# A change to a kernel

A Trainium2 kernel in raw Bass. Each change is traced through the code before it is run; then its result is given, and at the end why.

## The inputs

From the reference program:

~~~python
D_MODEL = 1024
BATCH = 1
SEQ = 128
DEPTH = 1
DEC_BATCH = 1
DEC_SEQ = 256
PAST_LEN = 128
GRID_W = 64
EPS = 1e-6
GLA_HEADS = 4
GLA_DK = 64
GLA_DV = 128
GLA_GATE_RANK = 16
GLA_GATE_NORM = 16.0
GLA_CHUNK = 32
GLA_KEY_W = GLA_HEADS * GLA_DK
GLA_VAL_W = GLA_HEADS * GLA_DV
MLA_HEADS = 4
Q_LORA = 256
KV_LORA = 128
NOPE_DIM = 64
ROPE_DIM = 32
V_DIM = 128
QK_DIM = NOPE_DIM + ROPE_DIM
MLA_OUT_W = MLA_HEADS * V_DIM
ROPE_THETA = 10000.0
ATTN_BLOCK = 128
MIX_W = GLA_VAL_W + MLA_OUT_W
IN_WIDTHS = (GLA_KEY_W, GLA_KEY_W, GLA_VAL_W, GLA_VAL_W, GLA_GATE_RANK, GLA_GATE_RANK, Q_LORA, KV_LORA, ROPE_DIM)
D_IN = sum(IN_WIDTHS)
N_EXPERTS = 64
TOP_K = 8
N_GROUPS = 8
TOPK_GROUPS = 4
D_EXPERT = 256
ROUTED_SCALE = 2.5
MOE_BLOCK = 128
kernel_name = 'hybrid_gla_mla_moe_diffusion_step'
~~~

The reference program's inputs, by name, type and shape:

~~~text
x_prompt: float32 [1, 128, 1024]
x_sample: float32 [1, 256, 1024]
c: float32 [1, 1024]
state_gla_fwd: float32 [1, 1, 4, 64, 128]
state_gla_bwd: float32 [1, 1, 4, 64, 128]
cache_mla_ckv: float32 [1, 1, 128, 128]
cache_mla_krope: float32 [1, 1, 128, 32]
c_ctx: float32 [1024]
w_ada: float32 [1, 1024, 6144]
b_ada: float32 [1, 6144]
g_norm1: float32 [1, 1024]
g_norm2: float32 [1, 1024]
w_in: float32 [1, 1024, 1984]
w_gk_fwd: float32 [1, 16, 256]
b_gk_fwd: float32 [1, 256]
w_gk_bwd: float32 [1, 16, 256]
b_gk_bwd: float32 [1, 256]
g_gla_out: float32 [1, 128]
g_q_lora: float32 [1, 256]
w_uq: float32 [1, 256, 384]
g_kv_lora: float32 [1, 128]
w_ukv: float32 [1, 128, 768]
g_qk_q: float32 [1, 96]
g_qk_k: float32 [1, 96]
w_out: float32 [1, 1024, 1024]
w_router: float32 [1, 1024, 64]
b_router: float32 [1, 64]
w_exp_gate: float32 [1, 64, 1024, 256]
w_exp_up: float32 [1, 64, 1024, 256]
w_exp_down: float32 [1, 64, 256, 1024]
w_sh_gate: float32 [1, 1024, 256]
w_sh_up: float32 [1, 1024, 256]
w_sh_down: float32 [1, 256, 1024]
~~~

## The kernel

This version passes the check below. Parts that the changes do not touch are left out, as marked.

~~~python
from contextlib import ExitStack
import numpy as np
import concourse.bass as bass
from concourse import mybir
F32 = mybir.dt.float32
F32R = mybir.dt.float32r
BF16 = mybir.dt.bfloat16
I32 = mybir.dt.int32
ALU = mybir.AluOpType
ACT = mybir.ActivationFunctionType
AX = mybir.AxisListType
P = 128
D = 1024
NC = D // P
NT = 3
TOK = NT * P
# ... lines 17 to 21 left out
NE, NG, TOPG, TOPK, DE = 64, 8, 4, 8, 256
# ... lines 23 to 26 left out
SLOT = 64
QTR = 32
QPU = P // QTR
PAIR = 2 * P
WIDE = 13
PINNED = (0, 1)
FREE = NE - len(PINNED)
NMAIN = NE // 2
NOVER = 56
NUNIT = NMAIN + NOVER // 2
UNITS = NUNIT + 2
NJOB = NE + NOVER
QMAIN, QOVER = NMAIN * QPU, 2 * NOVER
GCOL = 2 * QPU + 2
def shape_constants():
    i = np.arange(P)
    ident = np.eye(P, dtype=np.float32)
    before = (i[:, None] <= i[None, :]).astype(np.float32)
    after = (i[:, None] >= i[None, :]).astype(np.float32)
    strict = (i[:, None] < i[None, :]).astype(np.float32)
    half = ROPE // 4
# ... lines 48 to 56 left out
    earlier = np.broadcast_to((np.arange(NG)[None, :] < np.arange(NG)[:, None]).reshape(1, NG * NG), (P, NG * NG))
    over = np.broadcast_to(np.arange(NOVER).astype(np.float32), (P, NOVER))
    percol = np.arange(P)[:, None]
    last = 2 * NE * TOK
    key = -np.arange(NE).astype(np.float32)
    key[list(PINNED)] = -last * np.arange(1, len(PINNED) + 1)
    minus = np.broadcast_to(key, (P, NE))
    slots = np.where(np.isin(i, PINNED), SLOT + QTR, SLOT)[:, None]
    unit, quarter = np.arange(NMAIN)[:, None], np.arange(QPU)[None, :]
    wide = (unit > 0) & (unit <= WIDE)
    first = quarter < np.where(wide, 3, 2)
    ranks = np.where(first, unit - 1, FREE - unit)
    ranks[0] = np.where(first[0], FREE, FREE + 1)
    rankof = np.broadcast_to(ranks.reshape(1, -1), (P, QMAIN))
    turned = np.array([0, 2, 1, 0])[None, :]
    within = np.where(wide, turned, quarter % 2).reshape(1, -1)
    qoff = np.broadcast_to(QTR * np.concatenate([within, (np.arange(QOVER) % 2)[None]], 1), (P, QMAIN + QOVER))
    step = np.broadcast_to(SLOT * np.arange(TOK // SLOT), (P, TOK // SLOT))
    four = np.broadcast_to(4 * np.arange(NOVER // 4), (P, NOVER // 4))
# ... lines 76 to 95 stand in the diff
for _n, _w in (("g_gla_out", GDV), ("g_q_lora", QL), ("g_kv_lora", KL), ("g_qk_q", QK), ("g_qk_k", QK), ("b_router", NE)):
    RW[_n] = (_o, _w)
# ... lines 98 to 103 left out
def build(nc, A, O):
    ctx = ExitStack()
    with ctx:
        base = (nc.sbuf_base + 63) // 64 * 64
        def at(name, off, shape, dt=F32):
            return nc.alloc_sbuf_tensor_at(name, shape, dt, offset=base + int(off * KB))
        def sem(name):
            return ctx.enter_context(nc.semaphore(name))
# ... lines 112 to 160 left out
        ident, strict, ones = (keep[:, k * P:(k + 1) * P] for k in range(3))
# ... lines 162 to 172 left out
        def sm(*shape):
            n = int(np.prod(shape))
            a = small[:, small_used[0]:small_used[0] + n]
            small_used[0] += n
            if len(shape) == 2:
                a = a.rearrange("p (a b) -> p a b", b=shape[1])
            if len(shape) == 3:
                a = a.rearrange("p (a b c) -> p a b c", b=shape[1], c=shape[2])
            return a
# ... lines 182 to 205 left out
        ps = ctx.enter_context(nc.psum_tensor("ps", [P, 8, 512], F32))
# ... lines 207 to 212 left out
        S = {n: sem(n) for n in names}
# ... lines 214 to 218 left out
        xtmp = at("xtmp", 118, [P, D])
        w_router = at("w_router", 122, [P, NC, NE])
        x1 = at("x1", 46, [P, NT, D])
# ... lines 222 to 229 stand in the diff
        sh_a = [at(f"sh_a{t}", 58 + t, [P, DE]) for t in range(NT)]
        sh_aT = [at(f"sh_aT{t}", (201, 202, 123)[t], [P, 2, P]) for t in range(NT)]
        acc = at("acc", 34, [P, NT, D])
# ... lines 233 to 235 left out
        jobs = at("jobs", 9.5, [1, NJOB + 2], I32)
# ... lines 237 to 242 left out
        xs = at("xs", 62, [P, NC, PAIR])
# ... lines 244 to 247 left out
        first_pick = at("first_pick", 193, [P, NT, P], F32R)
# ... lines 249 to 255 left out
        def lc(n):
            return late[:, LCW[n][0]:LCW[n][0] + LCW[n][1]]
# ... lines 258 to 263 stand in the diff
            n = int(np.prod(shape))
            a = rt[:, rt_used[0]:rt_used[0] + n]
# ... lines 266 to 285 left out
        pcmp = rtile(NOVER // 4)
        slots = sm(4)
# ... lines 288 to 293 stand in the diff
        ss3, v3, r3, t3 = sm(NT), sm(NT), sm(NT), sm(NT)
# ... lines 295 to 302 stand in the diff
        gu_in = [sem(f"gu_in{k}") for k in range(2)]
        dn_in = [sem(f"dn_in{k}") for k in range(2)]
# ... lines 305 to 339 left out
        SPLIT = WIDE // 2 + 1
        AFTER = (5, SPLIT, 9)
# ... lines 342 to 348 left out
        def _(sp):
# ... lines 350 to 477 left out
            n_pairs = sp.value_load(jobs[0:1, NJOB:NJOB + 1], min_val=NMAIN // 2, max_val=NUNIT // 2)
# ... lines 479 to 487 left out
        def _(pe):
            def mm(out, l, r, first, last):
                return nc.tensor.matmul(out, l, r, start=first, stop=last)
# ... lines 491 to 569 left out
            first, second = range(NC // 2), range(NC // 2, NC)
# ... lines 571 to 786 left out
            def shared_up(t, cs=range(NC)):
                if cs[0] == 0:
                    pe.wait_ge(S["shgu_in"], 32)
                    pe.wait_ge(S["wo_sb"], wo_no[f"sg{t}"] - 2)
                o = wbank(f"sg{t}")
                for c in cs:
                    last = mm(o, h2T[:, c, t * P:(t + 1) * P], w_shgu[:, :, c, :], c == 0, c == NC - 1)
                if cs[-1] == NC - 1:
                    last.then_inc(S["wo_done"], 1)
# ... lines 796 to 801 left out
            def open_rest(n):
                if rest_no[n] > 3:
                    pe.wait_ge(S["rest_taken"], rest_no[n] - 3)
                return rbank(n)
            def shared_down(t):
                pe.wait_ge(S["shd_in"], 16)
                for n in range(2):
# ... lines 809 to 811 left out
                    last.then_inc(S["rest_done"], 1)
# ... lines 813 to 844 left out
            def gate_slots(first, bank=3):
                for k in range(first == 0, 2) if isinstance(first, int) else range(2):
                    for t in range(NT):
# ... lines 848 to 853 stand in the diff
            for t in range(NT):
                for b in range(t + 1):
# ... lines 856 to 863 left out
            mm(o[0:NE, NE:NE + 2], lc("minus")[0:1], ident[0:1, 0:2], False, True).then_inc(S["misc_done"], 1)
# ... lines 865 to 867 left out
            mm(o[0:1, 0:NE].rearrange("p (u j) -> p u j", j=2), lc("percol")[0:NE],
               ownm[0:NE].rearrange("e (u q) -> e u q", q=QPU)[:, :, 0::QPU - 1], True, True).then_inc(S["misc_done"], 1)
            pe.wait_ge(S["misc_sb"], freed_no["pos"])
            for n, z in (("tabP", posp), ("tabG", weight)):
                o = open_misc(n)
                if n == "tabG":
                    pe.wait_ge(S["weight_ready"], NT)
                for t in range(NT):
                    last = nc.tensor.transpose(o[0:NE, t * P:(t + 1) * P], z[:, t, :], ident)
                last.then_inc(S["misc_done"], 1)
            pe.wait_ge(S["first_pick"], 1)
# ... lines 879 to 885 stand in the diff
                o = open_misc(n)
# ... lines 887 to 892 left out
            shared_up(2, range(3, NC))
            pe.wait_ge(S["pick_ready"], 1)
# ... lines 895 to 900 stand in the diff
                mm(o[0:1, 0:NOVER], lc("percol")[0:NE], owner[0:NE], True, True)
                mm(o[0:1, NOVER:NOVER + 1], ntile[0:NE], ones[0:NE, 0:1], True, True).then_inc(S["rest_done"], 1)
                halves = owner[0:NE].unsqueeze(2).to_broadcast([NE, NOVER, 2])
# ... lines 904 to 908 left out
                last.then_inc(S["rest_done"], 1)
                o = open_rest("overK")
                for t in range(NT):
# ... lines 912 to 942 stand in the diff
            def down(p, half, wide):
                u = 2 * p + half
                pe.wait_ge(S["ast_ready"], u + 2)
# ... lines 946 to 952 left out
            def scatter(p, half, ks, rest_rows=0):
                i = 2 * p + half
                pe.wait_ge(S["place_ready"], i + 1)
                pe.wait_ge(S["yl_done"], 2 * i + 2)
# ... lines 957 to 968 stand in the diff
                                  ys[:, z, n * 512:(n + 1) * 512], z == 0, z == 1)
                    last.then_inc(S["scat_done"], 1)
            def scaled(k, unit, opens):
                n, t = last_order[k]
                h = slice(n * 512, (n + 1) * 512)
                if opens:
                    mm(ps[:, last_bank[k], :], place[:, unit, t * P:(t + 1) * P], yhigh[:, min(t, 1), h], True, False)
                    return mm(ps[:, last_bank[k], :], place[:, unit, t * P:(t + 1) * P], ylow[:, min(t, 1), h], False, False)
                return mm(ps[:, last_bank[k], :], place[:, unit, t * P:(t + 1) * P].bitcast(F32), yscaled[:, min(t, 1), h], False, True)
            pe.sem_inc(S["turned"], 1)
# ... lines 979 to 1045 stand in the diff
            final = pe.value_load(jobs[0:1, NJOB + 1:NJOB + 2], min_val=NMAIN // 2 - 1, max_val=NUNIT // 2 - 1)
            with pe.Fori(AFTER[2], final) as p:
                pair(p, False, AFTER_TILE[2])
# ... lines 1049 to 1055 stand in the diff
                pe.wait_ge(S["place_ready"], 2 * p + 2)
                pe.wait_ge(S["low_sb"], 4)
# ... lines 1058 to 1064 stand in the diff
                down(p, 1, False)
                pe.wait_ge(S["place_ready"], 2 * p + 3)
# ... lines 1067 to 1070 left out
        def _(act):
            chain = [0]
            def own(i):
                chain[0] += 1
                i.then_inc(S["act_chain"], 1)
                act.wait_ge(S["act_chain"], chain[0])
# ... lines 1077 to 1082 left out
            def take(n, out, w=512, rowsn=P, scale=None):
                act.wait_ge(S["proj_done"], proj_no[n] + 1)
                i = pbank(n, w)[0:rowsn]
                if scale is None:
                    nc.scalar.copy(out, i).then_inc(S["proj_sb"], 1)
# ... lines 1088 to 1096 left out
            act.sem_inc(S["rn_ln"], 1)
            root(v1, t1, r1)
            for c in range(NC):
                act.wait_ge(S["xT_done"], c + 1)
                nc.scalar.copy(hT[:, c, :], ps[:, 4 + c % 4, 0:TOK]).then_inc(S["xT_sb"], 1)
            for t in range(NT):
                act.wait_ge(S["proj_done"], proj_no[f"mla{t}"] + 1)
                nc.scalar.copy(lrM[:, t], pbank(f"mla{t}")[:, 0:32].unsqueeze(1).to_broadcast([P, 4, 32])).then_inc(S["lr_sb"], 1)
                nc.scalar.copy(mla[:, t, :], pbank(f"mla{t}")[:, 32:448]).then_inc(S["proj_sb"], 1)
# ... lines 1106 to 1109 left out
            act.sem_inc(S["rn_ln"], 1)
# ... lines 1111 to 1166 left out
            def norm2(t):
                if t == 2:
                    act.wait_ge(S["x1_half"], 1)
                    nc.scalar.activation(sq3[:, 0:512], x1[:, t, 0:512], ACT.Square, accum_out=ssa).then_inc(S["sq_half"], 1)
# ... lines 1171 to 1180 left out
            def scores_take(t):
# ... lines 1182 to 1184 left out
                act.sem_inc(S["hr_sb"], 1)
            def shared_silu(t):
# ... lines 1187 to 1189 left out
                nc.scalar.activation(sh_sil[:], wbank(f"sg{t}")[:, 0:DE], ACT.Silu).then_inc(S["sh_sil_ready"], 1)
            def shared_turned(t):
                act.wait_ge(S["hr_done"], hr_no[f"sa{t}"] + 1)
                nc.scalar.copy(sh_aT[t][:].rearrange("p f j -> p (f j)"), hbank(f"sa{t}", 2 * P)).then_inc(S["hr_sb"], 1)
# ... lines 1194 to 1202 left out
            act.wait_ge(S["h21_taken"], 1)
            act.sem_inc(S["hr_sb"], 1)
# ... lines 1205 to 1210 left out
            def silu(p, half):
                u = 2 * p + half
                act.wait_ge(S["up_done"], u + 1)
                act.wait_ge(S["gated"], u + 1)
                nc.scalar.activation(sil[:], ps[:, 0, 0:DE], ACT.Silu).then_inc(S["silu_done"], 1)
            def take_turned(p, half):
# ... lines 1217 to 1219 left out
                nc.scalar.copy(ast[:].rearrange("p f s -> p (f s)"), ps[:, 3, 0:2 * P]).then_inc(S["ast_ready"], 1)
            def high_y(p, half):
                u = 2 * p + half
                act.wait_ge(S["scat_done"], 6 * u + 6)
# ... lines 1224 to 1245 stand in the diff
                take_turned(p, 0)
# ... lines 1247 to 1255 stand in the diff
            act.wait_ge(S["tables_ready"], 1)
            n_pairs = act.value_load(jobs[0:1, NJOB:NJOB + 1], min_val=NMAIN // 2, max_val=NUNIT // 2)
            final = act.value_load(jobs[0:1, NJOB + 1:NJOB + 2], min_val=NMAIN // 2 - 1, max_val=NUNIT // 2 - 1)
            with act.Fori(SPLIT, final) as p:
                pair(p)
            with act.Fori(final, n_pairs) as p:
                for half in range(2):
                    silu(p, half)
                    take_turned(p, half)
                    if half == 0:
                        for k, (n, s) in enumerate(scale_order):
                            act.wait_ge(S["scaled_sb"], k + 1)
                            nc.scalar.copy(yhigh[:, s, n * 512:(n + 1) * 512], yscaled[:, s, n * 512:(n + 1) * 512]).then_inc(S["high_sb"], 1)
        @block.vector
        def _(dve):
            V = nc.vector
            chain = [0]
            def own(i):
                chain[0] += 1
                i.then_inc(S["dve_chain"], 1)
                dve.wait_ge(S["dve_chain"], chain[0])
# ... lines 1277 to 1302 left out
            V.memset(ps[:, 0, :], 0.0).then_inc(S["bank0_zero"], 1)
# ... lines 1304 to 1308 left out
            V.tensor_scalar(v1, ss1, 1.0 / D, EPS, ALU.mult, ALU.add).then_inc(S["rn_in"], 1)
# ... lines 1310 to 1546 left out
                        V.tensor_tensor(h2[:, t, h], x1[:, t, h], mul2[s][:, h], ALU.mult).then_inc(S["xm_ready"], 1)
# ... lines 1548 to 1590 left out
                own(V.tensor_tensor(tie, tie, tc("earlier").unsqueeze(1).to_broadcast([P, n, NG * NG]), ALU.mult))
# ... lines 1592 to 1610 left out
            def weights(a, b):
# ... lines 1612 to 1617 left out
                V.scalar_tensor_tensor(weight[:, a:b], weight[:, a:b], SCALE_OUT,
                                       wsum[:, a:b].unsqueeze(2).to_broadcast([P, n, NE]), ALU.mult, ALU.mult).then_inc(S["weight_ready"], 1)
# ... lines 1620 to 1633 left out
            V.tensor_copy(h2T[:, 4:8, 2 * P:3 * P], hbank("h21").rearrange("p (c j) -> p c j", c=4)).then_inc(S["h21_taken"], 1)
# ... lines 1635 to 1638 left out
            def shared_act(t):
                dve.wait_ge(S["sh_sil_ready"], t + 1)
                V.tensor_tensor(sh_a[t][:], wbank(f"sg{t}")[:, DE:], sh_sil[:], ALU.mult).then_inc(S["wo_sb"], 1)
                dve.wait_ge(S["wo_sb"], wo_no[f"sg{t}"] + 1)
                dve.sem_inc(S["sh_a_ready"], 1)
# ... lines 1644 to 1650 left out
            V.tensor_scalar(ownm[0:NE], lc("rankof")[0:NE], rank[0:NE], None, ALU.is_equal).then_inc(S["ownm_ready"], 1)
# ... lines 1652 to 1655 left out
            dve.sem_inc(S["jobs_ready"], 1)
            off = lc("qoff").unsqueeze(1)
            dve.wait_ge(S["weight_ready"], NT)
# ... lines 1659 to 1667 left out
            V.tensor_tensor(first_pick[:].rearrange("p t (j s) -> p t j s", s=QTR),
                            slotrow[:, 0:P].rearrange("p (j s) -> p j s", s=QTR).unsqueeze(1).to_broadcast([P, NT, QPU, QTR]),
                            posq[:, :, 0:QPU].unsqueeze(3).to_broadcast([P, NT, QPU, QTR]), ALU.is_equal).then_inc(S["first_pick"], 1)
# ... lines 1671 to 1681 stand in the diff
            V.tensor_scalar(wide[0:NE], rank[0:NE], float(WIDE), float(QTR), ALU.is_lt, ALU.mult)
            own(V.tensor_scalar(narrow[0:NE], rank[0:NE], float(FREE - WIDE), float(QTR), ALU.is_ge, ALU.mult))
            own(V.scalar_tensor_tensor(cap[0:NE], wide[0:NE], lc("slots")[0:NE], narrow[0:NE], ALU.add, ALU.subtract))
            own(V.tensor_tensor(excess[0:NE], ncol[0:NE, 1:2], cap[0:NE], ALU.subtract))
            own(V.tensor_scalar(cmpc[0:NE], lc("step")[0:NE], excess[0:NE], None, ALU.is_lt))
# ... lines 1687 to 1699 left out
            def picks(p):
                cols_ = posq[:, :, bass.ds(p * 2 * QPU, 2 * QPU)] if not isinstance(p, int) else posq[:, :, p * 2 * QPU:(p + 1) * 2 * QPU]
                V.tensor_tensor(pick[:].rearrange("p t (j s) -> p t j s", s=QTR),
                                slotrow.rearrange("p (j s) -> p j s", s=QTR).unsqueeze(1).to_broadcast([P, NT, 2 * QPU, QTR]),
                                cols_.unsqueeze(3).to_broadcast([P, NT, 2 * QPU, QTR]), ALU.is_equal).then_inc(S["pick_ready"], 1)
# ... lines 1705 to 1711 stand in the diff
                V.tensor_reduce(next_slots[:, 2:4], gtmp, AX.X, ALU.add).then_inc(S["next_ready"], 1)
            dve.wait_ge(S["misc_sb"], freed_no["tabK"])
            V.tensor_tensor(pick[:, :, P:].rearrange("p t (j s) -> p t j s", s=QTR),
                            slotrow[:, P:].rearrange("p (j s) -> p j s", s=QTR).unsqueeze(1).to_broadcast([P, NT, QPU, QTR]),
# ... lines 1716 to 1726 stand in the diff
            dve.wait_ge(S["misc_sb"], freed_no["start"])
            ov = lc("over")[0:NE]
# ... lines 1729 to 1734 left out
            def take_slots(p):
                dve.wait_ge(S["next_ready"], p + 1)
                V.tensor_copy(slots, next_slots).then_inc(S["slots_done"], 1)
# ... lines 1738 to 1747 stand in the diff
                dve.wait_ge(S["turned"], u + 1)
                V.scalar_tensor_tensor(act_a[:], ps[:, 0, DE:2 * DE], gslot[:, half:half + 1], sil[:], ALU.mult, ALU.mult)\
# ... lines 1750 to 1756 stand in the diff
            dve.sem_inc(S["acc_done"], 6)
            gated(0, 0)
            def low_y(p, half):
                u = 2 * p + half
                for n in range(2):
                    dve.wait_ge(S["yh_done"], 2 * u + n + 1)
                    h = slice(n * 512, (n + 1) * 512)
                    V.tensor_tensor(ys[:, 1, h], ps[:, 1 + n, :], ys[:].bitcast(F32)[:, 0, h], ALU.subtract).then_inc(S["yl_done"], 1)
            def add_scattered(p, half):
                i = 2 * p + half
                for k in range(6):
                    dve.wait_ge(S["scat_done"], 6 * i + k + 1)
                    a = acc[:, k // 2, k % 2 * 512:(k % 2 + 1) * 512]
                    V.tensor_tensor(a, a, ps[:, 4 + (6 * half + k) % 4, :], ALU.add).then_inc(S["acc_done"], 1)
            picks(1)
            tokens(0, 1)
# ... lines 1773 to 1789 stand in the diff
                u = 2 * p + half
                dve.wait_ge(S["scat_done"], 6 * u + 6)
                for n in range(2):
                    dve.wait_ge(S["y_done"], 2 * u + n + 3)
                    h = slice(n * 512, (n + 1) * 512)
                    for s in (1, 0):
                        last = V.tensor_tensor(yscaled[:, s, h], ps[:, 1 + n, :], gt2[:, s, h], ALU.mult)
                        if half == 0:
                            last.then_inc(S["scaled_sb"], 1)
                    if half == 0:
                        dve.wait_ge(S["scaled_sb"], 2 * n + 2)
                        dve.sem_inc(S["yl_done"], 1)
                    else:
                        last.then_inc(S["yl_done"], 1)
                if half == 0:
                    for k, (n, s) in enumerate(scale_order):
                        h = slice(n * 512, (n + 1) * 512)
                        dve.wait_ge(S["high_sb"], k + 1)
                        V.tensor_tensor(ylow[:, s, h], yscaled[:, s, h], yhigh[:].bitcast(F32)[:, s, h], ALU.subtract).then_inc(S["low_sb"], 1)
            def residual(t):
# ... lines 1810 to 1827 stand in the diff
                pair(p)
            def take_rest(n):
                dve.wait_ge(S["rest_done"], rest_no[n] + 1)
                return rbank(n)
            def taken(i):
                i.then_inc(S["rest_taken"], 1)
            i = take_rest("overR")
            own(V.tensor_copy(jobs[0:1, NE:NJOB], i[0:1, 0:NOVER]))
            taken(V.tensor_scalar(pcmp[0:1], lc("four")[0:1], i[0:1, NOVER:NOVER + 1], None, ALU.is_lt))
            dve.wait_ge(S["rest_taken"], 1)
# ... lines 1838 to 1842 left out
            taken(V.scalar_tensor_tensor(posq[:, :, QMAIN:QMAIN + QOVER], i[:, 0:NT * QOVER].rearrange("p (t j) -> p t j", t=NT), -1.0,
                                         off[:, :, QMAIN:].to_broadcast([P, NT, QOVER]), ALU.add, ALU.subtract))
            V.memset(gmov[:, :, NUNIT:, :].bitcast(F32), 0.0)
            taken(gates(take_rest("overK"), NMAIN, NUNIT))
            dve.wait_ge(S["rest_taken"], 3)
            dve.sem_inc(S["tables_ready"], 1)
            def add_shared(t):
                dve.wait_ge(S["acc_done"], 12 * AFTER[t])
                for n in range(2):
                    a = acc[:, t, n * 512:(n + 1) * 512]
                    taken(V.tensor_tensor(a, a, take_rest(f"sd{t}{n}"), ALU.add))
            add_shared(0)
            for t in range(1, NT):
                with dve.Fori(AFTER[t - 1], AFTER[t]) as p:
                    pair(p)
                add_shared(t)
            n_pairs = dve.value_load(jobs[0:1, NJOB:NJOB + 1], min_val=NMAIN // 2, max_val=NUNIT // 2)
            final = dve.value_load(jobs[0:1, NJOB + 1:NJOB + 2], min_val=NMAIN // 2 - 1, max_val=NUNIT // 2 - 1)
            with dve.Fori(AFTER[2], final) as p:
                pair(p)
            with dve.Fori(final, n_pairs) as p:
                gated(p, 0)
                add_scattered(p, 0)
                places(1)
                dve.wait_ge(S["gt2_in"], 32)
                dve.wait_ge(S["acc_done"], 12 * p + 6)
                residual(0)
                scaled_y(p, 0)
                residual(1)
                gated(p, 1)
                residual(2)
                scaled_y(p, 1)
                dve.wait_ge(S["z_ready"], NT)
                for k, (n, t) in enumerate(last_order):
                    dve.wait_ge(S["scat_done"], 12 * p + 13 + k)
                    h = slice(n * 512, (n + 1) * 512)
                    V.tensor_tensor(x1[:, t, h], x1[:, t, h], ps[:, last_bank[k], :], ALU.add).then_inc(S["y_ready"], 1)
        @block.gpsimd
        def _(pool):
            G = nc.gpsimd
            pool.wait_ge(S["ada1_used"], 2 * NC)
            G.memset(modrow[:], 0.0).then_inc(S["modrow_zero"], 1)
# ... lines 1885 to 1894 left out
            pool.sem_inc(S["krope_ready"], 1)
            pool.wait_ge(S["qe_ready"], 1)
            G.memset(stateP[:], 0.0).then_inc(S["zero_ready"], 1)
# ... lines 1898 to 1904 left out
            for t in range(NT):
                pool.wait_ge(S["misc_sb"], freed_no[f"A{t}1"])
# ... lines 1907 to 1939 stand in the diff
          "g_norm2", "w_in", "w_uq", "w_ukv", "w_out", "w_router", "w_exp_down", "w_sh_gate",
          "w_sh_up", "w_sh_down")
def kernel(**inputs):
# ... lines 1943 to 1947 left out
    arrays = {n: a[n] for n in _WHOLE}
# ... lines 1949 to 1954 left out
                                                          "b_router")])[None]
    gates = _np.zeros((2, 2, 32, P), _np.float32)
# ... lines 1957 to 1964 stand in the diff
    arrays["c_late"] = _np.ascontiguousarray(_np.concatenate([part(n) for n in LATE], 1))
    arrays["c_trunk"] = _np.ascontiguousarray(_np.concatenate([part(n) for n in CW if n not in KEEP + LATE], 1))
# ... lines 1967 to 1973 left out
~~~

## The check

Each version is built for the chip and then run in the instruction-level simulator with its race detector on. The run must end, and the outputs must be finite and agree with the reference within bounds. A version can fail by a data race, a semaphore race, a deadlock, NaN or inf, wrong values, a read of memory that it has not written, or a refusal by the build. The simulator fills memory that was never written with NaN and refuses most reads of bytes that still belong to an earlier tile.

## Change 1, to the kernel above

~~~diff
--- before.py
+++ after.py
@@ -76,20 +76,22 @@
     token = np.broadcast_to((TOK - np.arange(TOK)).astype(np.float32), (P, TOK))
     mine = (i[:, None] // QTR == (np.arange(2 * QPU) % QPU)[None, :]).astype(np.float32)
     number = TOK - i[:, None] - P * np.arange(NT)[None, :]
+    fan = (i[:, None] % QTR == i[None, :] % QTR).astype(np.float32)
+    piece = (QPU * TOK + i // QTR)[:, None]
     return np.ascontiguousarray(np.concatenate(
         [ident, before, after, strict, c, s, slot, earlier, np.ones((P, P)), token, mine, number,
-         over, percol, minus, rankof, qoff, step, four, slots], 1).astype(np.float32))
+         over, percol, minus, rankof, qoff, step, four, slots, fan, piece], 1).astype(np.float32))
 CW = {}
 _o = 0
 for _n, _w in (("ident", P), ("before", P), ("after", P), ("strict", P), ("cos", 2 * ROPE), ("sin", 2 * ROPE),
                ("slot", PAIR), ("earlier", NG * NG), ("ones", P), ("token", TOK), ("mine", 2 * QPU), ("number", NT),
                ("over", NOVER), ("percol", 1), ("minus", NE), ("rankof", QMAIN), ("qoff", QMAIN + QOVER),
-               ("step", TOK // SLOT), ("four", NOVER // 4), ("slots", 1)):
+               ("step", TOK // SLOT), ("four", NOVER // 4), ("slots", 1), ("fan", P), ("piece", 1)):
     CW[_n] = (_o, _w)
     _o += _w
 CONST_W = _o
 KEEP = ("ident", "strict", "ones", "slot")
-LATE = ("token", "mine", "number", "over", "percol", "minus", "rankof", "qoff", "step", "four", "slots")
+LATE = ("token", "mine", "number", "over", "percol", "minus", "rankof", "qoff", "step", "four", "slots", "fan", "piece")
 KEEP_W, LATE_W = (sum(CW[_n][1] for _n in _k) for _k in (KEEP, LATE))
 RW = {}
 _o = 0
@@ -222,8 +224,8 @@
         sq3 = at("sq3", 186, [P, D])
         h2 = at("h2", 34, [P, NT, D])
         h2T = at("h2T", 62, [P, NC, TOK])
-        xg = at("xg", 10, [P, 2, D])
-        slot_row = at("slot_row", 9, [P, 2], I32)
+        xg = at("xg", 10, [P, 2, QPU, D // QPU])
+        piece_row = at("piece_row", 9, [P, 2, QPU], I32)
         w_shgu = at("w_shgu", 94, [P, 2, NC, DE])
         w_shd = at("w_shd", 174, [P, 2, D])
         sh_sil = at("sh_sil", 61, [P, DE])
@@ -258,6 +260,7 @@
         token, mine, number = lc("token"), lc("mine"), lc("number")
         gt2 = at("gt2", 18, [P, 2, D])
         h2_dram = nc.dram_tensor("h2_spill", [TOK, D], F32, kind="Internal").ap()
+        h2_pieces = h2_dram.rearrange("t (g d) -> (t g) d", g=QPU)
         mod_dram = nc.dram_tensor("mod_spill", [4, 2, D], F32, kind="Internal").ap()
         rt_used = [0]
         def rtile(*shape):
@@ -288,6 +291,7 @@
         gtok, gslot = slots[:, 0:2], slots[:, 2:4]
         next_slots = sm(4)
         gtmp = sm(2, 2 * QPU)
+        fanned = sm(2, QPU)
         maskb = rtb[:, 0:3 * NE].rearrange("p (t e) -> p t e", e=NE)
         strictb, onesb = rtb[:, 3 * NE:3 * NE + P], rtb[:, 3 * NE + P:3 * NE + 2 * P]
         slotsb, countb = rtb[:, 3 * NE + 2 * P:4 * NE + 2 * P], rtb[:, 4 * NE + 2 * P:]
@@ -295,8 +299,8 @@
         ssa, va = sm(1), sm(1)
         names2 = ("x1_in w_router_in shgu_in shd_in late_in x1_ready sq_done h2_ready "
                  "score_ready mask_ready cnt_sb ownm_ready owner_ready jobs_ready tables_ready sh_sil_ready sh_a_ready "
-                 "begun weight_ready h21_taken x1_half sq_half xm_ready h2_out row_ready row_taken xt_done next_ready rest_done rest_taken gt2_in scaled_sb high_sb low_sb z_ready y_ready y_out "
-                 "first_pick first_gates first_row pick_ready gtmp_ready xs_act xs_dve gates_done slots_done place_ready up_done silu_done gated "
+                 "begun weight_ready h21_taken x1_half sq_half xm_ready h2_out row_ready next_ready rest_done rest_taken gt2_in scaled_sb high_sb low_sb z_ready y_ready y_out "
+                 "first_pick first_gates first_row pick_ready gtmp_ready xs_ready fan_ready fan_done gates_done slots_done place_ready up_done silu_done gated "
                  "turned ast_ready y_done yh_done yl_done scat_done acc_done").split()
         S.update({n: sem(n) for n in names2})
         xg_in = [sem(f"xg_in{k}") for k in range(2)]
@@ -848,6 +852,11 @@
                         g = gmov[:, t, first + k, :] if isinstance(first, int) else gmov[:, t, bass.ds(first + k, 1), :].rearrange("p a b -> p (a b)")
                         last = mm(ps[:, bank, PAIR + k * GCOL:PAIR + (k + 1) * GCOL], pick[:, t, k * P:(k + 1) * P], g, t == 0, t == NT - 1)
                 last.then_inc(S["gates_done"], 1)
+            def fan_out(k, halves, bank=3):
+                pe.wait_ge(S["fan_ready"], k + 1)
+                a, b = halves[0] * QPU, (halves[-1] + 1) * QPU
+                o = ps[:, bank, PAIR + 2 * GCOL:PAIR + 2 * GCOL + 2 * QPU]
+                mm(o[:, a:b], lc("fan"), fanned.rearrange("p k q -> p (k q)")[:, a:b], True, True).then_inc(S["fan_done"], 1)
             pe.wait_ge(S["mask_ready"], 1)
             pe.wait_ge(S["late_in"], 16)
             o = open_misc("pos")
@@ -879,7 +888,9 @@
             for t in range(NT):
                 last = mm(ps[:, 1, PAIR:PAIR + GCOL], first_pick[:, t, :], gmov[:, t, 0, :], t == 0, t == NT - 1)
             last.then_inc(S["first_gates"], 1)
-            shared_up(2, range(3))
+            shared_up(2, range(1))
+            fan_out(0, range(1), 1)
+            shared_up(2, range(1, 3))
             shared_turn(0)
             pe.wait_ge(S["misc_sb"], freed_no["tabG"])
             for n, z in (("tabJ", poT), ("tabK", gaT)):
@@ -895,6 +906,7 @@
             pe.wait_ge(S["hr_sb"], hr_no["sa0"] + 1)
             gate_slots(0, 1)
             shared_turn(1)
+            fan_out(1, range(1, 2), 1)
             def over_tables():
                 pe.wait_ge(S["owner_ready"], 1)
                 o = open_rest("overR")
@@ -912,31 +924,24 @@
                     w = o[:, t * QOVER:(t + 1) * QOVER].rearrange("p (j h) -> p j h", h=2)
                     last = mm(w, gaT[0:NE, t, :], halves, True, True)
                 last.then_inc(S["rest_done"], 1)
-            def tokens_t(half, n, first=False):
-                bank = 2 if first and n else 4 + 2 * half + n
-                for c in range(4):
-                    last = nc.tensor.transpose(ps[:, bank, c * P:(c + 1) * P], xg[:, half, 4 * n + c::NC], ident)
-                last.then_inc(S["xt_done"], 1)
             def columns(wide):
                 return ((0, 32, 0), (32, 64, 0), (64, 96, 0 if wide else 1), (96, P, 1))
             def up(p, half, wide):
                 u = 2 * p + half
                 pe.wait_ge(gu_in[half], 32 * p + 32)
                 pe.wait_ge(S["gated"], u + 1)
+                pe.wait_ge(S["xs_ready"], u + 1)
                 for c in range(NC):
-                    if c == 0:
-                        pe.wait_ge(S["xs_act"], 2 * p + half + 1)
-                    if c == 4:
-                        pe.wait_ge(S["xs_dve"], 2 * p + half + 1)
                     for a, b, j in columns(wide):
                         last = mm(ps[a:b, 0, :], xs[:, c, half * P + a:half * P + b], raw_gu[half][j][:, c, :], c == 0, c == NC - 1)
                 last.then_inc(S["up_done"], 1)
-            def turn(p, half, more):
+            def turn(p, half, slots_of):
                 u = 2 * p + half
                 pe.wait_ge(S["gated"], u + 2)
                 pe.wait_ge(S["ast_ready"], u + 1)
-                if more:
-                    pe.wait_ge(S["next_ready"], p + 2)
+                if slots_of is not None:
+                    pe.wait_ge(S["next_ready"], slots_of + 2)
+                    pe.wait_ge(S["row_ready"], slots_of + 2)
                 for f in range(2):
                     last = nc.tensor.transpose(ps[:, 3, f * P:(f + 1) * P], act_a[:, f::2], ident)
                 last.then_inc(S["turned"], 1)
@@ -957,12 +962,7 @@
                 if rest_rows:
                     pe.wait_ge(S["rest_taken"], rest_rows)
                 for k in ks:
-                    if half or k > 3:
-                        pe.wait_ge(S["acc_done"], 6 * i + k - 3)
-                    elif k == 2:
-                        pe.wait_ge(S["xs_act"], 2 * p + 2)
-                    elif k == 3:
-                        pe.wait_ge(S["xs_dve"], 2 * p + 2)
+                    pe.wait_ge(S["acc_done"], 6 * i + k - 3)
                     t, n = k // 2, k % 2
                     for z in range(2):
                         last = mm(ps[:, 4 + (6 * half + k) % 4, :], place[:, 1 - half, t * P:(t + 1) * P],
@@ -979,67 +979,55 @@
             pe.sem_inc(S["y_done"], 2)
             pe.sem_inc(S["scat_done"], 6)
             pe.wait_ge(S["wo_sb"], wo_no["sg1"] + 1)
-            pe.wait_ge(xg_in[0], 16)
-            for n in range(2):
-                tokens_t(0, n, True)
             pe.wait_ge(S["hr_sb"], hr_no["sa1"] + 1)
             up(0, 0, False)
             pe.wait_ge(S["next_ready"], 1)
             shared_turn(2)
-            turn(0, 0, False)
+            turn(0, 0, None)
             pe.wait_ge(S["misc_sb"], freed_all)
-            pe.wait_ge(xg_in[1], 16)
-            for n in range(2):
-                tokens_t(1, n)
             pe.wait_ge(S["pick_ready"], 2)
             pe.wait_ge(S["ast_ready"], 2)
             gate_slots(2)
             pe.wait_ge(S["hr_sb"], len(hr))
             down(0, 0, False)
+            fan_out(2, range(2))
             up(0, 1, True)
             scatter(0, 1, range(3))
-            turn(0, 1, True)
+            turn(0, 1, 0)
             scatter(0, 1, range(3, 6))
-            for half in range(2):
-                pe.wait_ge(xg_in[half], 32)
-                for n in range(2):
-                    pe.wait_ge(S["acc_done"], 9 + 2 * half + n)
-                    tokens_t(half, n)
+            pe.wait_ge(S["pick_ready"], 3)
+            pe.wait_ge(S["ast_ready"], 3)
+            gate_slots(4)
             down(0, 1, True)
             def pair(p, wide, rest_rows=0):
-                pe.wait_ge(S["pick_ready"], p + 2)
-                pe.wait_ge(S["ast_ready"], 2 * p + 1)
-                gate_slots(2 * p + 2)
+                fan_out(p + 2, range(2))
                 up(p, 0, wide)
                 scatter(p, 0, range(3), rest_rows)
-                turn(p, 0, True)
+                turn(p, 0, p)
                 scatter(p, 0, range(3, 6))
                 down(p, 0, wide)
                 up(p, 1, wide)
                 scatter(p, 1, range(3))
-                turn(p, 1, False)
+                turn(p, 1, None)
                 scatter(p, 1, range(3, 6))
-                for half in range(2):
-                    pe.wait_ge(xg_in[half], 16 * p + 32)
-                    for n in range(2):
-                        pe.wait_ge(S["acc_done"], 12 * p + 9 + 2 * half + n)
-                        tokens_t(half, n)
+                pe.wait_ge(S["pick_ready"], p + 3)
+                pe.wait_ge(S["ast_ready"], 2 * p + 3)
+                gate_slots(2 * p + 4)
                 down(p, 1, wide)
-            def tokens_copied(p):
-                pe.wait_ge(S["xs_act"], 2 * p + 2)
-                pe.wait_ge(S["xs_dve"], 2 * p + 2)
+            def scatters_added(p):
+                pe.wait_ge(S["acc_done"], 12 * p)
             with pe.Fori(1, AFTER[0]) as p:
                 pair(p, True)
-            tokens_copied(AFTER[0])
+            scatters_added(AFTER[0])
             over_tables()
             shared_down(0)
             with pe.Fori(AFTER[0], AFTER[1]) as p:
                 pair(p, True, AFTER_TILE[0])
-            tokens_copied(AFTER[1])
+            scatters_added(AFTER[1])
             shared_down(1)
             with pe.Fori(AFTER[1], AFTER[2]) as p:
                 pair(p, False, AFTER_TILE[1])
-            tokens_copied(AFTER[2])
+            scatters_added(AFTER[2])
             shared_down(2)
             pe.wait_ge(S["tables_ready"], 1)
             n_pairs = pe.value_load(jobs[0:1, NJOB:NJOB + 1], min_val=NMAIN // 2, max_val=NUNIT // 2)
@@ -1049,7 +1037,7 @@
             with pe.Fori(final, n_pairs) as p:
                 up(p, 0, False)
                 scatter(p, 0, range(3))
-                turn(p, 0, False)
+                turn(p, 0, None)
                 scatter(p, 0, range(3, 6))
                 down(p, 0, False)
                 up(p, 1, False)
@@ -1058,7 +1046,7 @@
                 pe.wait_ge(S["acc_done"], 12 * p + 6)
                 for k in range(4):
                     scaled(k, 0, True).then_inc(S["scat_done"], 1)
-                turn(p, 1, False)
+                turn(p, 1, None)
                 scaled(4, 0, True).then_inc(S["scat_done"], 1)
                 pe.wait_ge(S["ast_ready"], 2 * p + 3)
                 scaled(5, 0, True).then_inc(S["scat_done"], 1)
@@ -1224,22 +1212,13 @@
                 for n in range(2):
                     act.wait_ge(S["y_done"], 2 * u + n + 3)
                     nc.scalar.copy(ys[:, 0, n * 512:(n + 1) * 512], ps[:, 1 + n, :]).then_inc(S["yh_done"], 1)
-            def tokens(p, half):
-                act.wait_ge(S["xt_done"], 4 * p + 2 * half + 1)
-                nc.scalar.copy(xs[:, 0:4, half * P:(half + 1) * P], ps[:, 4 + 2 * half, :].rearrange("p (c s) -> p c s", c=4))\
-                    .then_inc(S["xs_act"], 1)
             act.sem_inc(S["ast_ready"], 1)
-            tokens(0, 0)
             silu(0, 0)
             shared_turned(2)
             take_turned(0, 0)
-            tokens(0, 1)
             high_y(0, 0)
             silu(0, 1)
             take_turned(0, 1)
-            act.wait_ge(S["up_done"], 2)
-            tokens(1, 0)
-            tokens(1, 1)
             high_y(0, 1)
             def pair(p):
                 silu(p, 0)
@@ -1247,9 +1226,6 @@
                 high_y(p, 0)
                 silu(p, 1)
                 take_turned(p, 1)
-                act.wait_ge(S["up_done"], 2 * p + 2)
-                tokens(p + 1, 0)
-                tokens(p + 1, 1)
                 high_y(p, 1)
             with act.Fori(1, SPLIT) as p:
                 pair(p)
@@ -1671,11 +1647,17 @@
             i = take("tabP")
             freed(V.tensor_copy(poT[0:NE].rearrange("p t j -> p (t j)"), i[0:NE, 0:TOK]))
             dve.wait_ge(S["first_gates"], 1)
+            def piece_rows(k, halves, s, bank=3):
+                dve.wait_ge(S["fan_done"], k + 1)
+                a, b = halves[0], halves[-1] + 1
+                o = ps[:, bank, PAIR + 2 * GCOL:PAIR + 2 * GCOL + 2 * QPU].rearrange("p (k q) -> p k q", k=2)
+                V.tensor_scalar(piece_row[:, a:b], o[:, a:b], -float(QPU), lc("piece"), ALU.mult, ALU.add).then_inc(S[s], 1)
             o = ps[:, 1, PAIR:PAIR + GCOL]
-            V.tensor_scalar(slot_row[:, 0:1], o[:, 2 * QPU:2 * QPU + 1], -1.0, float(TOK), ALU.mult, ALU.add).then_inc(S["first_row"], 1)
+            V.tensor_scalar(fanned[:, 0], mine[:, 0:QPU], o[:, 2 * QPU:2 * QPU + 1], None, ALU.mult).then_inc(S["fan_ready"], 1)
             V.tensor_copy(next_slots[:, 0:1], o[:, 2 * QPU:2 * QPU + 1])
             own(V.tensor_tensor(gtmp[:, 0, :], o[:, 0:2 * QPU], mine, ALU.mult))
             V.tensor_reduce(next_slots[:, 2:3], gtmp[:, 0, :], AX.X, ALU.add)
+            piece_rows(0, range(1), "first_row", 1)
             i = take("tabG")
             freed(V.tensor_copy(gaT[0:NE].rearrange("p t j -> p (t j)"), i[0:NE, 0:TOK]))
             shared_act(0)
@@ -1705,7 +1687,8 @@
             def gate_slots(p, bank=3):
                 dve.wait_ge(S["gates_done"], p + 1)
                 o = ps[:, bank, PAIR:PAIR + 2 * GCOL].rearrange("p (k g) -> p k g", k=2)
-                V.tensor_scalar(slot_row[:].unsqueeze(2), o[:, :, 2 * QPU:2 * QPU + 1], -1.0, float(TOK), ALU.mult, ALU.add).then_inc(S["row_ready"], 1)
+                V.tensor_tensor(fanned, mine[:, 0:QPU].unsqueeze(1).to_broadcast([P, 2, QPU]),
+                                o[:, :, 2 * QPU:2 * QPU + 1].to_broadcast([P, 2, QPU]), ALU.mult).then_inc(S["fan_ready"], 1)
                 V.tensor_copy(next_slots[:, 0:2].unsqueeze(2), o[:, :, 2 * QPU:2 * QPU + 1])
                 V.tensor_tensor(gtmp, o[:, :, 0:2 * QPU], mine.unsqueeze(1).to_broadcast([P, 2, 2 * QPU]), ALU.mult).then_inc(S["gtmp_ready"], 1)
                 dve.wait_ge(S["gtmp_ready"], p + 1)
@@ -1716,11 +1699,12 @@
                             posq[:, :, QPU:2 * QPU].unsqueeze(3).to_broadcast([P, NT, QPU, QTR]), ALU.is_equal).then_inc(S["pick_ready"], 1)
             dve.wait_ge(S["gates_done"], 1)
             o = ps[:, 1, PAIR + GCOL:PAIR + 2 * GCOL]
-            V.tensor_scalar(slot_row[:, 1:2], o[:, 2 * QPU:2 * QPU + 1], -1.0, float(TOK), ALU.mult, ALU.add).then_inc(S["row_ready"], 1)
+            V.tensor_scalar(fanned[:, 1], mine[:, 0:QPU], o[:, 2 * QPU:2 * QPU + 1], None, ALU.mult).then_inc(S["fan_ready"], 1)
             V.tensor_copy(next_slots[:, 1:2], o[:, 2 * QPU:2 * QPU + 1])
             V.tensor_tensor(gtmp[:, 1, :], o[:, 0:2 * QPU], mine, ALU.mult).then_inc(S["gtmp_ready"], 1)
             dve.wait_ge(S["gtmp_ready"], 1)
             V.tensor_reduce(next_slots[:, 3:4], gtmp[:, 1, :], AX.X, ALU.add).then_inc(S["next_ready"], 1)
+            piece_rows(1, range(1, 2), "row_ready", 1)
             shared_act(2)
             i = take("start")
             freed(V.tensor_copy(base[0:NE], i[0:NE, 0:1]))
@@ -1738,10 +1722,12 @@
                 dve.wait_ge(S["slots_done"], p + 1)
             def places(k):
                 V.tensor_scalar(place[:, k, :], token, gtok[:, k:k + 1], None, ALU.is_equal).then_inc(S["place_ready"], 1)
-            def tokens(p, half, bank=None):
-                dve.wait_ge(S["xt_done"], 4 * p + 2 * half + 2)
-                V.tensor_copy(xs[:, 4:8, half * P:(half + 1) * P], ps[:, bank or 5 + 2 * half, :].rearrange("p (c s) -> p c s", c=4))\
-                    .then_inc(S["xs_dve"], 1)
+            def tokens(p, half):
+                dve.wait_ge(xg_in[half], 16 * QPU * (p + 1))
+                if not isinstance(p, int) or p:
+                    dve.wait_ge(S["up_done"], 2 * p - 1 + half)
+                V.transpose(xs[:, :, half * P:(half + 1) * P].rearrange("p c (q s) -> p q c s", s=QTR),
+                            xg[:, half].rearrange("p q (c j) -> p q c j", j=QTR)).then_inc(S["xs_ready"], 1)
             def gated(p, half):
                 u = 2 * p + half
                 dve.wait_ge(S["silu_done"], u + 1)
@@ -1750,7 +1736,7 @@
                     .then_inc(S["gated"], 1)
             dve.sem_inc(S["gated"], 1)
             take_slots(0)
-            tokens(0, 0, 2)
+            tokens(0, 0)
             dve.sem_inc(S["place_ready"], 1)
             places(0)
             dve.sem_inc(S["yl_done"], 2)
@@ -1773,17 +1759,18 @@
             gate_slots(1)
             picks(2)
             places(1)
+            piece_rows(2, range(2), "row_ready")
             low_y(0, 0)
+            tokens(1, 0)
             gated(0, 1)
             dve.wait_ge(S["hr_sb"], len(hr))
             dve.wait_ge(S["h2_out"], 16 * NT)
             for k in range(6):
                 dve.wait_ge(S["scat_done"], 6 + k + 1)
                 V.tensor_copy(acc[:, k // 2, k % 2 * 512:(k % 2 + 1) * 512], ps[:, 4 + (6 + k) % 4, :]).then_inc(S["acc_done"], 1)
-            dve.wait_ge(S["up_done"], 2)
-            tokens(1, 0)
             tokens(1, 1)
             take_slots(1)
+            gate_slots(2)
             places(0)
             low_y(0, 1)
             def scaled_y(p, half):
@@ -1810,18 +1797,18 @@
                 own(V.tensor_tensor(acc[:, t], acc[:, t], gt2[:, min(t, 1)], ALU.mult))
                 V.tensor_tensor(x1[:, t], x1[:, t], acc[:, t], ALU.add).then_inc(S["z_ready"], 1)
             def pair(p):
-                gate_slots(p + 1)
+                piece_rows(p + 2, range(2), "row_ready")
                 picks(p + 2)
                 gated(p, 0)
                 add_scattered(p, 0)
                 places(1)
                 low_y(p, 0)
+                tokens(p + 1, 0)
                 gated(p, 1)
                 add_scattered(p, 1)
-                dve.wait_ge(S["up_done"], 2 * p + 2)
-                tokens(p + 1, 0)
                 tokens(p + 1, 1)
                 take_slots(p + 1)
+                gate_slots(p + 2)
                 places(0)
                 low_y(p, 1)
             with dve.Fori(1, AFTER[0]) as p:
@@ -1907,33 +1894,30 @@
                 G.tensor_tensor(attn[:, :, :, 0], attn[:, :, :, 0], attn[:, :, :, 1], ALU.add).then_inc(S["attn_ready"], 1)
             pool.wait_ge(S["g2_act"], 1)
             gain(2)
+            def fetch(half):
+                for q in range(QPU):
+                    G.indirect_dma_start(xg[:, half, q], None, h2_pieces, bass.IndirectOffsetOnAxis(ap=piece_row[:, half, q:q + 1], axis=0),
+                                         bounds_check=QPU * TOK - 1, oob_is_err=False).then_inc(xg_in[half], 16)
             def gather(p):
+                pool.wait_ge(S["xs_ready"], 2 * p)
                 pool.wait_ge(S["row_ready"], p + 1)
-                pool.sem_inc(S["row_taken"], 1)
                 for half in range(2):
-                    G.indirect_dma_start(xg[:, half], None, h2_dram, bass.IndirectOffsetOnAxis(ap=slot_row[:, half:half + 1], axis=0),
-                                         bounds_check=TOK - 1, oob_is_err=False)\
-                        .then_inc(xg_in[half], 16)
+                    fetch(half)
             pool.wait_ge(S["h2_ready"], 1)
             G.memset(xg[:], 0.0).then_inc(S["pool_chain"], 1)
             pool.wait_ge(S["pool_chain"], NT + 5)
             pool.wait_ge(S["h2_out"], 16 * NT)
             pool.wait_ge(S["first_row"], 1)
-            G.indirect_dma_start(xg[:, 0], None, h2_dram, bass.IndirectOffsetOnAxis(ap=slot_row[:, 0:1], axis=0),
-                                 bounds_check=TOK - 1, oob_is_err=False).then_inc(xg_in[0], 16)
+            fetch(0)
             pool.sem_inc(S["begun"], 1)
             pool.wait_ge(S["row_ready"], 1)
-            pool.sem_inc(S["row_taken"], 1)
-            G.indirect_dma_start(xg[:, 1], None, h2_dram, bass.IndirectOffsetOnAxis(ap=slot_row[:, 1:2], axis=0),
-                                 bounds_check=TOK - 1, oob_is_err=False).then_inc(xg_in[1], 16)
-            with pool.Fori(0, SPLIT) as p:
-                pool.wait_ge(S["xt_done"], 4 * p + 4)
-                gather(p + 1)
+            fetch(1)
+            with pool.Fori(1, SPLIT) as p:
+                gather(p)
             pool.wait_ge(S["tables_ready"], 1)
-            final = pool.value_load(jobs[0:1, NJOB + 1:NJOB + 2], min_val=NMAIN // 2 - 1, max_val=NUNIT // 2 - 1)
-            with pool.Fori(SPLIT, final) as p:
-                pool.wait_ge(S["xt_done"], 4 * p + 4)
-                gather(p + 1)
+            n_pairs = pool.value_load(jobs[0:1, NJOB:NJOB + 1], min_val=NMAIN // 2, max_val=NUNIT // 2)
+            with pool.Fori(SPLIT, n_pairs) as p:
+                gather(p)
 _OUTS = [("y_prompt", (1, P, D)), ("y_sample", (1, 2 * P, D)), ("new_fwd", (1, 1, GH, GDK, GDV)),
          ("new_bwd", (1, 1, GH, GDK, GDV)), ("new_ckv", (1, 1, P, KL)), ("new_krope", (1, 1, P, ROPE))]
 _WHOLE = ("x_prompt", "x_sample", "state_gla_fwd", "state_gla_bwd", "cache_mla_ckv", "cache_mla_krope", "w_ada", "b_ada",
@@ -1957,8 +1941,8 @@
     gates[0, :, 0:16] = a["w_gk_fwd"][0].reshape(16, 2, P).transpose(1, 0, 2)
     gates[1, :, 16:32] = a["w_gk_bwd"][0].reshape(16, 2, P).transpose(1, 0, 2)
     arrays["c_wgk"] = gates.reshape(P, P)
-    halves = [a[n][0].reshape(NE, P, NC, 1, DE) for n in ("w_exp_gate", "w_exp_up")]
-    arrays["c_gate_up"] = _np.concatenate(halves, 3).reshape(NE, P, 2 * NC * DE)
+    halves = [a[n][0].reshape(NE, QPU, NC, QTR, DE).transpose(0, 1, 3, 2, 4)[:, :, :, :, None] for n in ("w_exp_gate", "w_exp_up")]
+    arrays["c_gate_up"] = _np.concatenate(halves, 4).reshape(NE, P, 2 * NC * DE)
     const = shape_constants()
     part = lambda n: const[:, CW[n][0]:CW[n][0] + CW[n][1]]
     arrays["c_keep"] = _np.ascontiguousarray(_np.concatenate([part(n) for n in KEEP], 1))
~~~

### Trace

1. The hunks, in order.
- Constants: `fan` [P,P] and `piece` [P,1] are added to `CW` and `LATE`.
- `xg` becomes [P,2,4,256] at 10. `slot_row` becomes `piece_row` [P,2,4] I32 at 9. New: `h2_pieces` and `fanned` [P,2,4].
- Semaphores: out go `row_taken xt_done xs_act xs_dve`; in come `xs_ready fan_ready fan_done`.
- PE: `fan_out` writes bank 1 or 3, columns 276:284. `tokens_t` is gone, `gate_slots` runs one pair earlier, `turn` also waits for `row_ready`, and scatter waits become uniform.
- ACT: `tokens` is gone.
- DVE: `piece_rows`, `fanned` writes, and `tokens` by `V.transpose`; `gate_slots(p+2)` moves to the end of `pair`.
- Pool: four piece gathers per half.
- Host: the rows of `c_gate_up` are permuted.

2. Are the gathered rows right? `fanned[i,q]` is TOK-token of row i where i//32 = q. `fan` sums the rows with i%32 = m%32, so output [m,q] belongs to slot 32q+m%32. `piece_rows` forms 4*384+m//32-4*(384-token) = 4*token+m//32. An empty slot gives at least 1536, above the bound 1535, and is skipped over memory already set by `G.memset(xg[:], 0.0)`. All values are small exact integers.

3. Does the layout match the weights? The transpose takes `xg[32b+s, q, 32c+j]` to `xs[32b+j, c, 32q+s]`, feature 256b+32c+j. The host's reshape (4,8,32) and transpose put that same row at partition 32b+j, chunk c. It stays in 32x32 blocks, the size the Trainium skill's VectorE page gives for its transpose. The values agree.

4. Space. `piece_row` takes 32 bytes at 9 and `jobs` starts at 9.5; `xg` keeps 8 KiB. `LATE_W` goes from 905 to 1034 columns, 3620 to 4136 bytes. The allocations of `late` and `small` are left out, so neither neighbour can be checked.

5. Is `xs` written over live `h2T` (62 to 74)? `tokens(0, 0)` waits for `xg_in[0]` 64. DVE has earlier passed `shared_act(2)`, which waits for `sh_sil_ready` 3, hence for the whole of `shared_up(2)`. Closed. For p = 1, halves 0 and 1 wait for `up_done` 1 and 2, the ups that read those halves; for p = 6, 11 and 12. Each equals the number of the previous up of that half.

6. Gather reuse. `gather(p)` waits for `xs_ready` 2p, after both transposes of pair p-1, and for `row_ready` p+1. `piece_rows(2)` overwrites pair 0's rows after `tokens(0,0)` and `tokens(0,1)` waited for 64 on both gather semaphores. In `pair(p)`, `piece_rows(p+2)` overwrites rows of pair p, whose `xg_in` reached 64(p+1) in `tokens(p,1)`. Each wait is the total of every DMA issued on its semaphore so far, so an early partial increment cannot satisfy it.

7. Can the start deadlock? Pair 0: `gate_slots(1)` on DVE needs `gates_done` 2, from PE `gate_slots(2)`, which needs `pick_ready` 2 and `ast_ready` 2. Both exist. `fan_out(2)` then needs `fan_ready` 3, which `gate_slots(1)` gives; `piece_rows(2)` gives `row_ready` 2, so `gather(1)` runs and `tokens(1,0)` ends. `turn(0,1,0)` gets `next_ready` 2 and `row_ready` 2. `gate_slots(4)` gets `pick_ready` 3 and `ast_ready` 3. No cycle.

8. Middle and end. At p = 5, `fan_out(7)` needs `fan_ready` 8, from DVE `gate_slots(6)` at the end of pair 4. The last `pair` is final-1 = n_pairs-2; it gives `row_ready` n_pairs, which the last `gather(n_pairs-1)` needs. PE reads gate units up to 2*n_pairs+1 = 61 at n_pairs = 30, inside `UNITS` = 62. The counts meet.

9. Scatter banks. Step 6i+k shares its bank with the step four earlier, added at `acc_done` 6i+k-3: exactly the uniform wait. `scatters_added(5)` waits for 60 = 6*9+6. These replace the removed token waits.

10. New PSUM neighbours. In `turn`, the transposes write bank 3 columns 0:256, while DVE reads gate and fan columns above 256. The waits on `next_ready` and `row_ready` keep PE off the bank during those reads. `shared_turn(2)` into the shared banks follows `next_ready` 1; `piece_rows(1)` precedes `shared_act(2)` on DVE, and no `sh_a_ready` 3 exists before that. The wait inside `shared_turn` is left out.

11. Is `fan_out` kept off the bank too? DVE on bank 1:
`V.tensor_scalar(fanned[:, 0], ...).then_inc(S["fan_ready"], 1)`
`V.tensor_copy(next_slots[:, 0:1], o[:, 2 * QPU:2 * QPU + 1])`
`own(V.tensor_tensor(gtmp[:, 0, :], o[:, 0:2 * QPU], mine, ALU.mult))`.
The increment is on the first instruction; the next two still read bank 1. PE waits only with `pe.wait_ge(S["fan_ready"], k + 1)` and then writes bank 1, columns 276:280, in all four quadrants. No later wait stands between. The columns (256:275 read, 276:284 written) are disjoint, so no byte is wrong by address. The Trainium skill's PSUM page, however, says a TensorE write and a VectorE access to one bank and quadrant at the same time are a collision even at disjoint columns, and that guarding is by bank and quadrant.

12. Does anything else order them at k = 0? PE runs one `shared_up(2, range(1))` chunk before the wait; this only takes time. At k = 1 the same holds: `fanned[:, 1]` increments, then the `next_slots` copy and the `gtmp` product read bank 1 while PE, after `shared_turn(1)`, may already sit at `fan_ready` 2. If so, the matmul starts beside the copy.

13. In the loops, `gate_slots(p+2)` on DVE increments `fan_ready` first, then reads bank 3 twice. Within one loop PE has only `down(p, 1, wide)` before `fan_out(p+3)`. DVE must first finish the last scatter addition, the 1024-element transpose and `take_slots`, so PE may be the one waiting. `next_ready`, which covers both reads, is awaited only later, in `turn(p, 0, p)`. The pair is unordered on most trips.

14. Is it harmless because the earlier code had such pairs? The old `turn` waited for `next_ready` although it touches other columns than the gates, and the printed scatter, silu and gated exchanges all complete before another engine enters the bank. No printed line closes the new pair.

15. Weighing. Arithmetic, counts and buffer reuse hold. The unordered pair is PE's fan matmul against DVE's gate reads, first in bank 1 and then in bank 3 on most pairs. It is met at k = 0 if the check orders by semaphores, and very plausibly at k = 1 if it needs actual overlap. Less certain is the unseen room after `late` and `small`. The forecast is a PSUM bank conflict; the doubt is whether the detector flags disjoint columns of one bank.

Verdict before the run: it fails with a data race (chance of passing: 41 in 100).

### Result

The version failed with a data race.

~~~text
PsumBankConflict: PSUM bank conflict (core 0): PE WRITE(ps) and the earlier DVE READ(ps) both use PSUM bank 1, partitions 0-31, and nothing orders them: the earlier instruction is DVE instruction #379 and engine PE is only synchronized with DVE instructions through #377.
Prior Instruction I-4208 : DVE TensorTensor out=[dt.float32@small_50_set+398:[[600, 128], [1, 8]]] in=[dt.float32@ps_set+768:[[4096, 128], [1, 8]], dt.float32@late_130_set+384:[[1034, 128], [1, 8]]] op=AluOpType.mult  update:S[dve_chain]++1
Current Instruction I-1541 :  PE Matmult wait:S[fan_ready]>=1 out=[dt.float32@ps_set+788:[[4096, 128], [1, 4]]] in=[dt.float32@small_50_set+414:[[600, 128], [1, 4]], dt.float32@late_130_set+905:[[1034, 128], [1, 128]]] start_tensor_calc=True stop_tensor_calc=True tile_size=(128, 128) tile_position=(0, 0)  update:S[fan_done]++1
~~~

## Why change 1 failed

Another version passed the same check. Against the failing version (the hunks that bear on the fault; 9 others are left out):

~~~diff
--- before.py
+++ after.py
@@ -1653,9 +1653,10 @@
                 o = ps[:, bank, PAIR + 2 * GCOL:PAIR + 2 * GCOL + 2 * QPU].rearrange("p (k q) -> p k q", k=2)
                 V.tensor_scalar(piece_row[:, a:b], o[:, a:b], -float(QPU), lc("piece"), ALU.mult, ALU.add).then_inc(S[s], 1)
             o = ps[:, 1, PAIR:PAIR + GCOL]
-            V.tensor_scalar(fanned[:, 0], mine[:, 0:QPU], o[:, 2 * QPU:2 * QPU + 1], None, ALU.mult).then_inc(S["fan_ready"], 1)
+            V.tensor_scalar(fanned[:, 0], mine[:, 0:QPU], o[:, 2 * QPU:2 * QPU + 1], None, ALU.mult)
             V.tensor_copy(next_slots[:, 0:1], o[:, 2 * QPU:2 * QPU + 1])
-            own(V.tensor_tensor(gtmp[:, 0, :], o[:, 0:2 * QPU], mine, ALU.mult))
+            V.tensor_tensor(gtmp[:, 0, :], o[:, 0:2 * QPU], mine, ALU.mult).then_inc(S["fan_ready"], 1)
+            dve.wait_ge(S["fan_ready"], 1)
             V.tensor_reduce(next_slots[:, 2:3], gtmp[:, 0, :], AX.X, ALU.add)
             piece_rows(0, range(1), "first_row", 1)
             i = take("tabG")
@@ -1687,10 +1688,10 @@
             def gate_slots(p, bank=3):
                 dve.wait_ge(S["gates_done"], p + 1)
                 o = ps[:, bank, PAIR:PAIR + 2 * GCOL].rearrange("p (k g) -> p k g", k=2)
+                V.tensor_tensor(gtmp, o[:, :, 0:2 * QPU], mine.unsqueeze(1).to_broadcast([P, 2, 2 * QPU]), ALU.mult).then_inc(S["gtmp_ready"], 1)
+                V.tensor_copy(next_slots[:, 0:2].unsqueeze(2), o[:, :, 2 * QPU:2 * QPU + 1])
                 V.tensor_tensor(fanned, mine[:, 0:QPU].unsqueeze(1).to_broadcast([P, 2, QPU]),
                                 o[:, :, 2 * QPU:2 * QPU + 1].to_broadcast([P, 2, QPU]), ALU.mult).then_inc(S["fan_ready"], 1)
-                V.tensor_copy(next_slots[:, 0:2].unsqueeze(2), o[:, :, 2 * QPU:2 * QPU + 1])
-                V.tensor_tensor(gtmp, o[:, :, 0:2 * QPU], mine.unsqueeze(1).to_broadcast([P, 2, 2 * QPU]), ALU.mult).then_inc(S["gtmp_ready"], 1)
                 dve.wait_ge(S["gtmp_ready"], p + 1)
                 V.tensor_reduce(next_slots[:, 2:4], gtmp, AX.X, ALU.add).then_inc(S["next_ready"], 1)
             dve.wait_ge(S["misc_sb"], freed_no["tabK"])
@@ -1699,9 +1700,9 @@
                             posq[:, :, QPU:2 * QPU].unsqueeze(3).to_broadcast([P, NT, QPU, QTR]), ALU.is_equal).then_inc(S["pick_ready"], 1)
             dve.wait_ge(S["gates_done"], 1)
             o = ps[:, 1, PAIR + GCOL:PAIR + 2 * GCOL]
-            V.tensor_scalar(fanned[:, 1], mine[:, 0:QPU], o[:, 2 * QPU:2 * QPU + 1], None, ALU.mult).then_inc(S["fan_ready"], 1)
             V.tensor_copy(next_slots[:, 1:2], o[:, 2 * QPU:2 * QPU + 1])
             V.tensor_tensor(gtmp[:, 1, :], o[:, 0:2 * QPU], mine, ALU.mult).then_inc(S["gtmp_ready"], 1)
+            V.tensor_scalar(fanned[:, 1], mine[:, 0:QPU], o[:, 2 * QPU:2 * QPU + 1], None, ALU.mult).then_inc(S["fan_ready"], 1)
             dve.wait_ge(S["gtmp_ready"], 1)
             V.tensor_reduce(next_slots[:, 3:4], gtmp[:, 1, :], AX.X, ALU.add).then_inc(S["next_ready"], 1)
             piece_rows(1, range(1, 2), "row_ready", 1)
~~~

On DVE the increment of `fan_ready` sits on the first of three reads of bank 1, `V.tensor_scalar(fanned[:, 0], ...).then_inc(S["fan_ready"], 1)`. The `next_slots` copy and the `gtmp` product still read the bank afterwards. PE's new `fan_out(0, range(1), 1)` waits only for `fan_ready` 1 and then writes the same bank.

The message fits: DVE is known to PE through #377 (the `fanned` write), and #379 is the `gtmp` product reading from ps+768, bank 1 column 256. PE writes ps+788, column 276. The columns are disjoint, but the rule goes by bank and quadrant, as the message and the Trainium skill's PSUM page both state.

Before the change these two reads were safe. The next PE writes to bank 1, in `shared_turn(0)` and `gate_slots(0, 1)`, waited for `sh_a_ready` 1 and `pick_ready` 1, both issued later on DVE. In bank 3, `turn` waited for `next_ready`.

The repair puts the increment on the last read at all three places: `gtmp` for k = 0, `fanned` for k = 1 and in the loop's `gate_slots`. DVE is FIFO, so this is a cure. The removed `row_taken` has no printed waiter, and the message does not involve it. A chip is exposed too whenever the accesses overlap in time: the PSUM page reports an error and wrong read data.

The trace in hindsight. The forecast was right. Step 11 decided it, naming the exact pair, instruction and bank of the message. Step 13 is false in one place: for the `gate_slots(p+2)` it discusses, it says `next_ready` "is awaited only later, in `turn(p, 0, p)`". That turn asks for p+2, which `gate_slots(p+1)` gives. The value p+3 is awaited in `turn(p+1, 0, p+1)`, after `fan_out(p+3)`, so its finding stands for most trips. The result settles the doubt whether disjoint columns of one bank are flagged, and that the build accepted the space left open in step 4. The pairs of steps 12 and 13, at k = 1 and in the loops, were not run to a message; the passing version has neither. Step 10 left `shared_turn`'s wait open, on left-out lines.

To carry over. When a new PE write into a PSUM bank is released by a semaphore, check that the increment sits on the last read of that bank by the other engine, on a later compute instruction of that engine, or behind a wait or an explicit drain of that engine that covers that read, whatever columns each touches, and not on an earlier read that merely produces the operand.
